# A change to a kernel

A Trainium2 kernel in raw Bass. Each change is traced through the code before it is run; then its result is given, and at the end why.

## The inputs

From the reference program:

~~~python
D_MODEL = 1024
BATCH = 1
SEQ = 256
DEPTH = 1
CHUNK = 128
N_SGU_GROUPS = 8
SGU_WIDTH = D_MODEL
SGU_GROUP_DIM = SGU_WIDTH // N_SGU_GROUPS
N_HEADS = 8
HEAD_DIM = 128
ATTN_WIDTH = N_HEADS * HEAD_DIM
Q_BLOCK = 128
D_FF = -(-8 * D_MODEL // (3 * 256)) * 256
EPS = 1e-6
_IN_SIZES = (SGU_WIDTH, SGU_WIDTH, ATTN_WIDTH, ATTN_WIDTH, ATTN_WIDTH, D_MODEL, D_MODEL, N_HEADS)
IN_WIDTH = sum(_IN_SIZES)
IN_SPLITS = tuple(int(s) for s in np.cumsum(_IN_SIZES)[:-1])
GRID_W = 64
N_MEM = 256
HEAD_DIM_2 = 64
MIX_WIDTH = D_MODEL
POOL_WIDTH = MIX_WIDTH // 4
POOL_WINDOWS = (2, 4, 8, 16)
POOL_GROUP = POOL_WIDTH // len(POOL_WINDOWS)
MLSTM_WIDTH = MIX_WIDTH // 4
MLSTM_HEADS = MLSTM_WIDTH // HEAD_DIM_2
MLSTM_CHUNK = 128
MLSTM_CONV = 5
ATTN_Q_WIDTH = MIX_WIDTH // 2
ATTN_Q_HEADS = ATTN_Q_WIDTH // HEAD_DIM_2
ATTN_KV_HEADS = ATTN_Q_HEADS // 4
ATTN_KV_WIDTH = ATTN_KV_HEADS * HEAD_DIM_2
ROPE_THETA = 10000.0
IN_COLS = sum(IN_SPLITS_2)
CA_HEADS = 4
N_EXPERTS = 16
def setup_inputs(seed=0):
    out = dict(first_inputs(seed))
    for name, value in second_inputs(seed + 1).items():
        if name != "x":
            out[name + "_2"] = value
    return out
def setup_inputs(seed=0):
    import zlib
    import numpy as np
    out = dict(_drawn_inputs(seed))
    spreads = {}
    factors = {'norm_mix_g_2': 2.904,
     'pool_scale_2': 4.181,
     'mlstm_norm_g_2': 6.765,
     'q_norm_g_2': 8.0,
     'k_norm_g_2': 8.0,
     'norm_mem_g_2': 8.0,
     'norm_ffn_g_2': 3.372}
    for name, (base, spread) in spreads.items():
        noise = np.random.default_rng([zlib.crc32(name.encode()), seed]).standard_normal(out[name].shape)
        drawn = base * np.exp(spread * noise) if base else spread * noise
        out[name] = jnp.asarray(drawn.astype(out[name].dtype))
    for name, factor in factors.items():
        out[name] = (out[name] * factor).astype(out[name].dtype)
    return out
~~~

## The kernel

This version passes the check below. Parts that the changes do not touch are left out, as marked.

~~~python
from contextlib import ExitStack
import numpy as np
import concourse.bass as bass
from concourse import mybir
F32 = mybir.dt.float32
F32R = mybir.dt.float32r
ALU = mybir.AluOpType
ACT = mybir.ActivationFunctionType
AX = mybir.AxisListType
P = 128
TOK, D = 256, 1024
TT = TOK // P
KT = D // P
NC = 512
EPS = 1e-6
# ... lines 16 to 26 left out
NE, CAP, EFF = 16, 32, 2048
# ... lines 28 to 35 left out
BODY = 2
# ... lines 37 to 92 left out
def build(nc, A, out):
    ctx = ExitStack()
    with ctx:
# ... lines 96 to 98 left out
        def sig(name):
            if name not in sems:
                sems[name] = ctx.enter_context(nc.semaphore(name))
            return sems[name]
# ... lines 103 to 119 left out
        with ExitStack() as parts:
            for region, width, dt in (("ring", SLOTS * SLOT, F32), ("split", 4 * HALF, F32R), ("big", 3 * TT * D, F32R),
# ... lines 122 to 126 left out
                as_f32r[region] = parts.enter_context(nc.sbuf_tensor(f"{region}_r", [P, width], dt))
# ... lines 128 to 133 left out
        round_r, c_pair, m_pair = (as_f32r[region] for region in ("round", "c_pair", "m_pair"))
# ... lines 135 to 156 left out
        def R(name, w=P, parts=P, off=0):
            return round_r[0:parts, RCOL[name] + off:RCOL[name] + off + w]
        ident = C("ident")
# ... lines 160 to 224 left out
        SS, VV, RR, T_a, T_b = st[:, 0:4], st[:, 4:24], st[:, 24:44], st[:, 44:64], st[:, 64:84]
# ... lines 226 to 252 left out
        psB = ctx.enter_context(nc.psum_tensor("psB", [P, 4, NC], F32))
# ... lines 254 to 263 left out
        def add(name, parts, halves=None, first_only=False):
# ... lines 265 to 279 left out
        def add_cols(name, w, c0, n=NC, halves=None):
# ... lines 281 to 350 left out
        MEAN = (RR[:, 0:2], VV[:, 0:2], power[:, 0:2])
        ROOTS = dict(n1=(R1, VV[:, 0:2], power[:, 0:2]), ln=MEAN, post1=MEAN, n2=MEAN, post2=MEAN, n3=MEAN,
# ... lines 353 to 381 left out
        def _(sp):
            sp.dma_start(ident, A["consts"][:, 0:P]).then_inc(sig("ident_vecs_loaded"), 16)
# ... lines 384 to 409 left out
            def expert_load(n, e=None):
# ... lines 411 to 424 left out
                if s is None:
                    for i, count, dst in SPREAD:
                        c0, c1 = int(i * NC), int((i + count) * NC)
                        sp.dma_start(dst, src[:, c0:c1]).then_inc(expert_signal(n, True), 16)
# ... lines 429 to 453 left out
            sp.wait_ge(sig("rows_normed"), NORMS.index("n5") * TT + TT)
# ... lines 455 to 473 left out
        def _(pe):
# ... lines 475 to 492 left out
            def passes(name, b, xs, tag=None, count=True):
# ... lines 494 to 498 left out
                for j in range(3):
# ... lines 500 to 502 left out
                    def wait_x(k, j=j):
                        if tag and j == 0:
                            pe.wait_ge(sig("xh_ready"), SPLIT_TURNS.index(tag) * 4 + k // 2 + 1)
# ... lines 506 to 548 left out
            def feat_major_wide(ps, name, tag=None):
                for b in range(2):
# ... lines 551 to 557 left out
                    for f in range(2):
# ... lines 559 to 562 left out
                        if tag and b == 0 and f == 0:
                            for i, x_ready in enumerate(("xh_ready", "xl_ready")):
                                for k in range(KT):
                                    pe.wait_ge(sig(x_ready), SPLIT_TURNS.index(tag) * 4 + k // 2 + 1)
                                    pe.matmul(dst[:, i * TOK:(i + 1) * TOK], hi[:, k, fs], HTS[i][:, k, :],
                                              start=(i == 0 and k == 0), stop=False, skip_group_check=True)
                        else:
                            for k in range(KT):
                                pe.matmul(dst, hi[:, k, fs], HTW[:, k, :], start=(k == 0), stop=False, skip_group_check=True)
                        if f == 0:
                            pe.wait_ge(*lo_signal(n))
                        for k in range(KT):
                            ins = pe.matmul(dst[:, 0:TOK], lo[:, k, fs], HTS[0][:, k, :], start=False, stop=(k == KT - 1),
                                            skip_group_check=True)
                    ins.then_inc(sig("piece_used"), 1)
            def keep_warm(spare, n, src=None):
                for _ in range(n):
                    pe.matmul(spare, ident, C("le", spare.shape[1]) if src is None else src, start=True, stop=True)
            def gate_partials(first, n, ps, tag=None):
                for i, x_ready in enumerate(("xh_ready", "xl_ready")):
                    for k in range(KT):
                        c, o = 32 * (k % 4), first + k * n
                        if tag:
                            pe.wait_ge(sig(x_ready), SPLIT_TURNS.index(tag) * 4 + k // 2 + 1)
                        ins = pe.matmul(ps[c:c + 32, 0, 0:TOK], GATE_W[:, o:o + 32], HTS[i][:, k, :].bitcast(F32),
                                        start=(i == 0 and k < 4), stop=(i == 1 and k >= 4), skip_group_check=True)
                return ins
            def transposes(tag, src, made=None, tiles=range(KT)):
                for t in range(TT):
                    if tag == "n1":
                        pe.wait_ge(sig(f"x{t}_loaded"), 16)
                    elif made is None:
                        pe.wait_ge(sig("rows_normed"), NORMS.index(tag) * TT + t + 1)
                    else:
                        pe.wait_ge(sig(made[0]), made[1])
                    for k in tiles:
                        ins = pe.transpose(psB[:, k // 2, (k % 2) * TOK + t * P:(k % 2) * TOK + (t + 1) * P],
                                           src[:, t, k * P:(k + 1) * P], ident)
                        if t == TT - 1 and k % 2 == 1:
                            ins.then_inc(sig("turned"), 1)
            def turn_tile(tag, ps, t, x_ready):
                for k in range(KT):
                    pe.wait_ge(sig(x_ready), 2 * t + k // (KT // 2) + 1)
                    ins = pe.transpose(ps[:, k // 2, (k % 2) * TOK + t * P:(k % 2) * TOK + (t + 1) * P],
                                       X[:, t, k * P:(k + 1) * P], ident)
                    if k % 2 == 1 and t == 1:
                        ins.then_inc(sig("turned"), 1)
            def warm_up(n):
                for _ in range(n):
                    pe.matmul(psA[:, 1, 0:TOK], c_pair[:, 0:P], c_pair[:, :], start=True, stop=True)
# ... lines 613 to 615 left out
            pe.transpose(psA[:, 0, 0:NROW], VROWS, C("ident", NROW, NROW)).then_inc(sig("cols_tr"), 1)
            warm_up(8)
            transposes("n1", X)
            keep_warm(psA[:, 1, 0:P], 4, X[:, 0, 0:P])
# ... lines 620 to 653 left out
            def scores1(grp):
                for b in range(4):
# ... lines 656 to 659 left out
                        pe.wait_ge(sig("c_ready"), 1)
                        pe.wait_ge(sig("k_ready"), 1)
                        pe.wait_ge(sig("q_ready"), 1)
                    else:
                        pe.wait_ge(sig("p1_exp"), 4)
                        pe.wait_ge(sig("k_ready"), 2)
                    for t in range(TT):
# ... lines 667 to 674 stand in the diff
                if grp == 1:
                    pe.wait_ge(sig("pt1_ready"), 1)
                    pe.wait_ge(sig("yb_ready"), 1)
                for b in range(4):
                    h = 4 * grp + b
                    for j in range(3):
                        ins = pe.transpose(psB[:, b, j * P:(j + 1) * P], PB[:, h, j * P:(j + 1) * P], ident)
# ... lines 682 to 768 left out
            upper = [(0, 2, le2[:, hi_t]), (1, 2, C("le")), (1, 3, ler2[:, hi_t]), (0, 3, C("le_rev")), (1, 0, ident), (0, 1, C("anti"))]
            both = [(0, 2, le2, slice(0, TOK)), (1, 3, ler2, slice(0, TOK)), (1, 2, C("le"), hi_t), (0, 3, C("le_rev"), hi_t)]
            lower = [(0, 2, le2[:, lo_t]), (1, 3, ler2[:, lo_t]), (0, 0, ident), (1, 1, C("anti"))]
            for i in range(6):
                if i < 4:
                    t, c, m, cs = both[i]
                    pe.matmul(psB[0:8, 2, cs], GPv[:, t, c, :], m, start=(i == 0), stop=(i == 3), skip_group_check=True)
                    t, c, m = lower[i]
                    pe.matmul(psB[32:40, 0, lo_t], GPv[:, t, c, :], m, start=(i == 0), stop=(i == 3), skip_group_check=True)
                t, c, m = upper[i]
                ins = pe.matmul(psB[64:72, 0, hi_t], GPv[:, t, c, :], m, start=(i == 0), stop=(i == 5), skip_group_check=True)
# ... lines 780 to 782 left out
            for t in range(TT):
                ins = pe.transpose(psB[:, 0, t * P:(t + 1) * P], ROWS4[:, t * P:(t + 1) * P], ident)
            ins.then_inc(sig("tk8_tr"), 1)
            tok_major_split(0, "mvo", rows=(1,))
            def ml_products(pair):
# ... lines 788 to 795 left out
                ins.then_inc(sig("ml_mm"), 1)
            def ml_masks(h):
                ps = ML_SPREAD[h % 2]
                if h >= 2:
                    pe.wait_ge(sig("ex_ready"), 2 * (h - 1))
                for d, mask in enumerate(("neg_lt", "neg_gt")):
                    r = M_PAIR[d]
                    sel = R("sel", P, P, (4 * d + h) * P)
# ... lines 804 to 813 stand in the diff
                for d in range(2):
                    base = d * 130
                    a = AM[h % 2][:, d, :]
                    if d == 0:
                        parts = [(0, [(0, 0)]), (1, [(P, 0), (TOK, 1)])]
                    else:
                        parts = [(0, [(0, 0), (P, 1)]), (1, [(TOK, 1)])]
                    for t, terms in parts:
                        for i, (c0, s) in enumerate(terms):
                            ins = pe.matmul(products[:, base + t * 65:base + (t + 1) * 65], a[:, c0:c0 + P],
# ... lines 824 to 840 left out
            for b in range(2):
                for part in range(2):
                    cs = slice(part * TOK, (part + 1) * TOK)
                    for j, x, w, _ in passes("akvup", b, HTS, count=(part == 0)):
                        for t in range(TT):
                            for k in range(h):
                                ins = pe.matmul(psA[:, 2 + part, t * TOK:(t + 1) * TOK], x[:, b * h + k, t * P:(t + 1) * P], w[:, k, cs],
                                                start=(b == 0 and j == 0 and t == 0 and k == 0), stop=(b == 1 and j == 2 and k == h - 1),
                                                skip_group_check=True)
# ... lines 850 to 855 left out
            for i in range(4):
                for t in range(TT):
                    ins = pe.transpose(psB[:, i // 2, (i % 2) * TOK + t * P:(i % 2) * TOK + (t + 1) * P], RQ[:, t, i, :], ident)
# ... lines 859 to 862 left out
            for i in range(2):
                for s in range(TT):
                    for b in range(2):
                        g = 2 * i + b
                        ins = pe.matmul(psA[64 * b:64 * b + 64, 0, i * TOK:(i + 1) * TOK], UP[:, s, g * 64:(g + 1) * 64], band[:, g, s, :],
                                        start=(s == 0), stop=(s == 1), skip_group_check=True)
            ins.then_inc(sig("pool_mm"), 1)
            pe.wait_ge(sig("rope_ready"), 3)
            for t in range(TT):
                ins = pe.transpose(psB[:, 2, t * P:(t + 1) * P], RQ[:, t, 4, :], ident)
# ... lines 873 to 888 left out
            def at_turn(i):
# ... lines 890 to 892 left out
                for g in range(AT_KV):
                    pe.wait_ge(sig("p2_ready"), 2 * i + g + 1)
                    for t in range(TT):
                        for k in range(2):
                            ins = pe.transpose(psB[:, 2 + g, k * TOK + t * P:k * TOK + (t + 1) * P],
                                               P2[:, 2 * (i % 2) + g, t, k * P:(k + 1) * P], ident)
                    ins.then_inc(sig("pt2_tr"), 1)
            def at_values(i):
                pe.wait_ge(sig("pt2_ready"), 2 * i + 2)
                for k in range(2):
                    for g in range(AT_KV):
                        ins = pe.matmul(psB[64 * g:64 * g + 64, 2, 0:TOK], AV[:, k, g * 64:(g + 1) * 64], PT2[:, g, k, :],
                                        start=(k == 0), stop=(k == 1), skip_group_check=True)
                ins.then_inc(sig("pv2_mm"), 1)
            def merged_plain(k, count, ts=range(TT)):
                w = slot[where["w2a"] % SLOTS].rearrange("p (k n) -> p k n", n=D)[:, 2 + W2_PLAIN.index(k), :]
# ... lines 909 to 914 left out
            def merged_split(k, count, ts=range(TT)):
                name, b, r = W2_SPLIT[k]
                n = pieces[name][b][0]
                w_hi, w_lo = (part[n % 2].rearrange("p (k n) -> p k n", n=D)[:, r, :] for part in (W_HI, W_LO))
# ... lines 919 to 970 left out
            for t in range(TT):
                for i in range(2):
                    ins = pe.transpose(psB[:, 0, i * TOK + t * P:i * TOK + (t + 1) * P], YM[:, t, i * P:(i + 1) * P], ident)
# ... lines 974 to 977 left out
            def turn_last(t, ks):
                for k in ks:
                    ins = pe.transpose(turned_last(t, k // 2)[:, (k % 2) * P:(k % 2 + 1) * P], X[:, t, k * P:(k + 1) * P], ident)
                    if k % 2 == 1:
                        ins.then_inc(sig("turned"), 1)
            def residual_sum(c, t, half):
                sl = slice(half * TOK, (half + 1) * TOK)
                return pe.matmul(psA[:, 2 * c + t, sl], ident, X[:, t, c * NC + sl.start:c * NC + sl.stop], start=(half == 0), stop=(half == 1),
                                 skip_group_check=True)
# ... lines 987 to 999 left out
            def ca_turn(h):
# ... lines 1001 to 1003 left out
                for t in range(TT):
                    for k in range(2):
                        ins = pe.transpose(psA[:, 2 + h % 2, k * TOK + t * P:k * TOK + (t + 1) * P],
                                           P3[:, h, t, k * P:(k + 1) * P], ident)
# ... lines 1008 to 1067 left out
            for k in range(KT):
                wait_h("n5", k, 1)
                j = k % 4
                ins = pe.matmul(psB[32 * j:32 * j + 32, 0, 0:TOK], WR[:, k, :], HT5[:, k, :],
                                start=(k < 4), stop=(k >= 4), skip_group_check=True)
# ... lines 1073 to 1082 left out
            for t in range(TT):
                ins = pe.transpose(psB[0:NE, 1, t * P:(t + 1) * P], AFF[:, t, :], ident)
            ins.then_inc(sig("router_mm"), 1)
            for half in range(2):
                ins = residual_sum(1, 1, half)
            ins.then_inc(sig("sums"), 1)
            keep_warm(psB[:, 3, 0:TOK], 6)
            keep_warm(psB[:, 3, 0:P], 1)
            pe.wait_ge(sig("picks_ready"), 1)
# ... lines 1092 to 1098 stand in the diff
            pe.matmul(psB[:, 1, NE:2 * NE], C("le"), MKT[:, 1, :], start=False, stop=True).then_inc(sig("router_mm"), 1)
            def gather(c0, bank=3, ks=range(KT)):
                for k in ks:
                    for t in range(TT):
# ... lines 1103 to 1109 stand in the diff
            keep_warm(psB[:, 2, 0:TOK], 1)
            def blocks(s):
                return [s[:, i * NC:(i + 1) * NC] for i in range(SLOT // NC)]
            def expert_pair(e=None):
                for q in range(BODY):
                    def expert_slot(j, half=None):
                        n = q * E_SLOTS + j
# ... lines 1117 to 1127 left out
                    for k in range(GU_SLOTS):
                        if end and k > 0:
                            keep_warm(psB[:, 2, 0:TOK], 3)
# ... lines 1131 to 1136 left out
                        for o in range(2):
                            for j in range(4):
                                ins = pe.matmul(psB[32 * j:32 * j + 32, o, :], XC[:, k, :],
                                                w[4 * o + j],
                                                start=(k == 0), stop=(k == GU_SLOTS - 1), skip_group_check=True)
                        ins.then_inc(sig("slot_used"), 1)
                        if k == 3:
# ... lines 1144 to 1146 left out
                            for t in range(TT):
                                ins = pe.matmul(psB[:, 3, t * P:(t + 1) * P], GSC[:, t, :, :].rearrange("p r n -> p (r n)"),
                                                ident, start=True, stop=True)
                            ins.then_inc(sig("e_gc_mm"), 1)
                    if end:
                        keep_warm(psB[:, 2, 0:TOK], 2)
                    pe.wait_ge(sig("e_he"), pair_count(e, BODY, q + 1))
                    pe.wait_ge(sig("e_gc"), pair_count(e, BODY, q + 1))
                    for c in range(4):
                        ins = pe.transpose(psB[:, 3, c * P:(c + 1) * P], HE[:, c * P:(c + 1) * P], ident)
                    ins.then_inc(sig("e_he_tr"), 1)
                    if end:
                        keep_warm(psB[:, 2, 0:TOK], 1)
# ... lines 1160 to 1164 left out
                    for j in range(DN_SLOTS):
                        if end and 0 < j < DN_SLOTS - 1:
                            keep_warm(psB[:, 3, 0:TOK], j)
                        for c2 in range(2):
                            if end and j == DN_SLOTS - 1 and c2 == 1:
                                keep_warm(psB[:, 3, 0:TOK], 2)
                            if c2 == 0 or end and j == DN_SLOTS - 1:
                                w = expert_slot(GU_SLOTS + j, c2 if end and j == DN_SLOTS - 1 else None)
                            for n in range(2):
                                for r in range(2):
                                    c = 2 * c2 + r
                                    g = 2 * n + r
                                    if w[2 * c + n] is None:
                                        for h in range(2):
                                            ins = pe.matmul(psB[32 * g:32 * g + 32, 2, h * TOK:(h + 1) * TOK],
                                                            HTE[:, c, 32 * j:32 * j + 32], SPREAD[h - 2][2],
                                                            start=False, stop=False, skip_group_check=True)
                                        continue
                                    ins = pe.matmul(psB[32 * g:32 * g + 32, 2, :], HTE[:, c, 32 * j:32 * j + 32], w[2 * c + n],
                                                    start=(j == 0 and c2 == 0), stop=(j == DN_SLOTS - 1 and c2 == 1),
                                                    skip_group_check=True)
                        ins.then_inc(sig("slot_used"), 1)
                    pe.wait_ge(sig("e_dn"), pair_count(e, BODY, q + 1))
                    for n, t in LAST_SUMS:
                        pe.matmul(psA[:, 2 * n + t, :], GC[64 * n:64 * n + 64, t, :], DN[64 * n:64 * n + 64, :],
                                  start=False, stop=True, skip_group_check=True).then_inc(sig("sums"), 1)
# ... lines 1191 to 1195 left out
        def _(act):
# ... lines 1197 to 1202 left out
            SQ5 = [XN[:, 0, :], XN[:, 1, 0:NC], XN[:, 1, NC:D]]
            def stream_square(x_ready, i, junk):
                t, c0, n = ((0, 0, D), (1, 0, NC), (1, NC, NC))[i]
                act.wait_ge(sig(x_ready), i + 2)
                a.activation(junk[i], X[:, t, c0:c0 + n], ACT.Square, accum_out=SS[:, i:i + 1]).then_inc(sig("squares"), 1)
# ... lines 1208 to 1222 left out
            def square(tag, src):
                ins = a.activation(XN[:, 0, :], src, ACT.Square, accum_out=SS[:, 0:1])
                ins.then_inc(sig("squares"), 1)
            act.wait_ge(sig("pair_zeroed"), 1)
            a.activation(junkA[:, 0:1], c_pair[:, 0:1].bitcast(F32), ACT.Square)
# ... lines 1228 to 1243 left out
            act.wait_ge(sig("root_ready"), 1)
# ... lines 1245 to 1249 left out
            a.copy(R("ident"), ident).then_inc(sig("consts_rounded"), 1)
# ... lines 1251 to 1343 left out
            for i in range(4):
                a.activation(junkA[:, :], psB[:, i, :], ACT.Square, accum_out=SS[:, i:i + 1]).then_inc(sig("post_squares"), 1)
# ... lines 1346 to 1386 left out
            def ml_exp(h):
                ps = ML_SPREAD[h % 2]
                for d in range(2):
                    act.wait_ge(sig("ml_mm"), 5 * (h // 2) + (d + 1, d + 4)[h % 2])
                    if h >= 2:
                        act.wait_ge(sig("am_ready"), 2 * (h - 2) + d + 1)
                    for s in range(TT):
                        c0, n = ((0, TOK), (TOK, P))[s] if d == 0 else ((0, P), (P, TOK))[s]
# ... lines 1395 to 1511 left out
            tile_copies("n5", 0, HT5)
            stream_square("x4_ready", 1, SQ5)
            tile_copies("n5", 1, HT5)
# ... lines 1515 to 1532 left out
            for i, (c, t) in enumerate(LAST_SUMS):
                act.wait_ge(sig("sums"), 4 * NE - 3 + i + 1)
                a.activation(junkA[:, :], psA[:, 2 * c + t, :], ACT.Square, accum_out=SS[:, i:i + 1]).then_inc(sig("post_squares"), 1)
                act.wait_ge(sig("post_squares"), 8 + i + 1)
            act.wait_ge(sig("root_ready"), list(ROOTS).index("last0") + 1)
# ... lines 1538 to 1542 left out
        def _(pool):
            def root(name):
                dst, src, half = ROOTS[name]
                pool.wait_ge(sig("mean_ready"), list(ROOTS).index(name) + 1)
                nc.gpsimd.tensor_tensor(dst, src, half, ALU.pow).then_inc(sig("root_ready"), 1)
# ... lines 1548 to 1555 left out
            pool.dma_start(gain[:, 0:D], A["sgu_norm_g"].to_broadcast([P, D])).then_inc(sig("gain_loaded"), 16)
# ... lines 1557 to 1559 left out
            pool.dma_start(gain2, A["mix_post_g"].to_broadcast([P, D])).then_inc(sig("gain_loaded"), 16)
            pool.dma_start(brow, A["rows"].to_broadcast([P, NBROW])).then_inc(sig("small_loaded"), 16)
# ... lines 1562 to 1565 left out
            pool.dma_start(gain[:, 0:D], A["ffn_post_g"].to_broadcast([P, D])).then_inc(sig("gain_loaded"), 16)
# ... lines 1567 to 1600 left out
            pool.dma_start(gain[:, 0:D], A["final_norm_g_2"].rearrange("(a n) -> a n", a=1).to_broadcast([P, D])).then_inc(sig("gain_loaded"), 16)
# ... lines 1602 to 1604 left out
        def _(dve):
            v = nc.vector
            chain = [0]
            def link(ins):
                chain[0] += 1
                ins.then_inc(sig("dve_chain"), 1)
                dve.wait_ge(sig("dve_chain"), chain[0])
            def root(ins, name):
                ins.then_inc(sig("mean_ready"), 1)
                dve.wait_ge(sig("root_ready"), list(ROOTS).index(name) + 1)
            def norm_rows(tag):
                link(v.tensor_tensor_reduce(XN[:, 1, :], X[:, 1, :], X[:, 1, :], 1.0, 0.0, ALU.mult, ALU.add, SS[:, 1:2]))
                dve.wait_ge(sig("squares"), NORMS.index(tag) + 1)
                root(v.tensor_scalar(VV[:, 0:2], SS[:, 0:2], 1.0 / D, EPS, ALU.mult, ALU.add), tag)
# ... lines 1619 to 1626 left out
            def operand_lo(tag, row=None, banks=range(4), dst=HTS):
                for b in banks:
                    dve.wait_ge(sig("xh_ready"), SPLIT_TURNS.index(tag) * 4 + b + 1)
# ... lines 1630 to 1637 left out
            def post_norm(n, ps, g, halves, loaded, done_name):
# ... lines 1639 to 1644 left out
                link(v.tensor_tensor(VV[:, 0:2], SS[:, 0:2], SS[:, 2:4], ALU.add))
                root(v.tensor_scalar(VV[:, 0:2], VV[:, 0:2], 1.0 / D, EPS, ALU.mult, ALU.add), f"post{n}")
                for t in range(TT):
                    ins = v.scalar_tensor_tensor(X[:, t, :], XN[:, t, :], RR[:, t:t + 1], X[:, t, :], ALU.mult, ALU.add)
                ins.then_inc(sig(done_name), 1)
                dve.wait_ge(sig(done_name), 1)
            v.memset(c_pair[:, :].bitcast(F32), 0.0).then_inc(sig("pair_zeroed"), 1)
# ... lines 1652 to 1665 left out
            v.tensor_scalar(VV[:, 0:2], SS[:, 0:2], 1.0 / D, EPS, ALU.mult, ALU.add).then_inc(sig("mean_ready"), 1)
            dve.wait_ge(sig("root_ready"), 1)
            for t in range(TT):
                v.tensor_scalar(DG[:, t, :], ident, R1[:, t:t + 1], None, ALU.mult).then_inc(sig("rows_normed"), 1)
            split_lo("vs1")
            dve.wait_ge(sig("consts_loaded"), 16 * 2)
            v.tensor_tensor(WT, WS,
                            C("le").rearrange("p (a t) -> p a t", a=1).to_broadcast([P, H1, P]), ALU.mult).then_inc(sig("wT_ready"), 1)
# ... lines 1674 to 1681 left out
            link(v.tensor_scalar(z, z, bf_col[:, 0:1], None, ALU.add))
# ... lines 1683 to 1691 left out
            root(v.tensor_scalar(VV[:, 0:2], MV[:, :, 1], EPS, None, ALU.add), "ln")
            split_lo("u1", 0)
            dve.wait_ge(sig("gain_loaded"), 16)
            for t in range(TT):
                link(v.scalar_tensor_tensor(VS[:, t, :], VS[:, t, :], MV[:, t, 0:1], gain[:, 0:D], ALU.subtract, ALU.mult))
# ... lines 1697 to 1702 left out
            link(v.tensor_tensor_scan(CN, z, z, 0.0, ALU.add, ALU.max))
            link(v.tensor_copy(c_pair[0:H1, :], CN))
            v.tensor_tensor(c_pair[LO_ROW:PAIR_ROWS, :], CN, c_pair[0:H1, :].bitcast(F32), ALU.subtract).then_inc(sig("c_ready"), 1)
            split_lo("ga0", 0)
            split_lo("ga0", 1)
            for t in range(TT):
                dve.wait_ge(sig("mix_mm"), t + 1)
                dve.wait_ge(sig("u_gelu"), 2)
                for g in range(H1):
                    r = ROW["b_spatial"] + g
                    ya = YA[:, t, g * P:(g + 1) * P]
                    ins = v.scalar_tensor_tensor(ya, psB[:, 2 * t + g // 4, (g % 4) * P:(g % 4 + 1) * P], cols[:, r:r + 1], ya,
                                                 ALU.add, ALU.mult)
# ... lines 1716 to 1723 left out
            per_token = RB.rearrange("p (a n) -> p a n", a=1).to_broadcast([P, 4, TOK])
            for c in range(2):
                dve.wait_ge(sig("part_copied"), c + 1)
                q = QT[:, 4 * c:4 * c + 4, :]
                link(v.tensor_tensor(q, q, (psB, psA)[c][:, :, 0:TOK], ALU.add))
                v.scalar_tensor_tensor(q, q, P ** -0.5, per_token, ALU.mult, ALU.mult).then_inc(sig("q_ready"), 1)
                split_lo(f"k{c}")
            def copy_k(c):
                dve.wait_ge(sig("part_copied"), 2 + c + 1)
                keys = KTt[:, 4 * c:4 * c + 4, :]
                link(v.tensor_tensor(keys, keys, (psB, psA)[c][:, :, 0:TOK], ALU.add))
# ... lines 1735 to 1740 stand in the diff
            def copy_va(c):
                after_slot(dve, f"va{c}")
                for t in range(TT):
                    ins = v.tensor_scalar(VA[:, t, c * NC:(c + 1) * NC], psA[:, 2 * c + t, :], R1[:, t:t + 1], None, ALU.mult)
                ins.then_inc(sig("va_ready"), 1)
            def gated(grp):
                dve.wait_ge(sig("pv1_mm"), grp + 1)
# ... lines 1748 to 1756 left out
                v.tensor_tensor(YA[:, :, sl], YA[:, :, sl], SG[:, :, sl], ALU.add).then_inc(sig("yb_ready"), 1)
# ... lines 1758 to 1782 left out
            for c in range(N_GU):
                ps, hid = (psA, psB)[c % 2], SIL[:, c % 2, :, :]
                dve.wait_ge(sig("silu_ready"), 3 * c + 1)
                v.tensor_tensor(hid, hid, ps[:, 0:2, 0:TOK], ALU.add).then_inc(sig("gate_summed"), 1)
                split_lo(f"gu{c + 1}" if c + 1 < N_GU else "down0", 0)
                dve.wait_ge(sig("silu_ready"), 3 * c + 3)
                link(v.tensor_tensor(UPS, UPS, ps[:, 2:4, 0:TOK], ALU.add))
# ... lines 1790 to 1796 left out
            post_norm(2, psB, gain[:, 0:D], (DOWN_LAST, DOWN_LAST), 3, "x2_ready")
# ... lines 1798 to 1801 left out
            v.tensor_tensor(w, w, g.rearrange("p (k a) -> p k a", a=1).to_broadcast([P, KT, NE]), ALU.mult).then_inc(sig("wr_ready"), 1)
# ... lines 1803 to 1808 left out
            link(v.tensor_tensor(gz, psB[:, 1, 0:32].rearrange("p (t h) -> p t h", t=TT),
                                 gb_bc.rearrange("p (a h) -> p a h", a=1).to_broadcast([P, TT, 16]), ALU.add))
# ... lines 1811 to 1819 left out
            def conv(b):
                dve.wait_ge(sig("first_tap"), b + 1)
                for j in range(1, CONV):
                    for c in (2 * b, 2 * b + 1):
                        r = ROW["mlstm_conv_w_2"] + j * 4 + c
                        ins = v.scalar_tensor_tensor(QM[:, c, :], CQ[:, c, j:j + TOK], cols[:, r:r + 1], QM[:, c, :], ALU.mult, ALU.add)
# ... lines 1826 to 1847 left out
            def ml_decay(h):
                products = ML_PRODUCT[h % 2]
                dve.wait_ge(sig("ml_mm"), 5 * (h // 2) + 3)
# ... lines 1851 to 1885 left out
            for t in (1, 0):
                if t == 0:
                    dve.wait_ge(sig("q2_squares"), 1)
                v.tensor_tensor(QK[:, t, 0:AT_H, :], psA[:, t, :].rearrange("p (h d) -> p h d", d=AT_D),
                                qg_bc.rearrange("p (a d) -> p a d", a=1).to_broadcast([P, AT_H, AT_D]), ALU.mult).then_inc(sig("aq_gained"), 1)
            split_lo("akvup", 1)
            for t in range(TT):
                dve.wait_ge(sig("q2_squares"), t + 1)
                ins = v.tensor_reduce(VV[:, 10 * t:10 * t + AT_H], RQ[:, t, 0:4, :].rearrange("p i (g d) -> p (i g) d", d=AT_D), AX.X, ALU.add)
            ins.then_inc(sig("aq_ready"), 1)
            dve.wait_ge(sig("aq_ready"), 1)
            v.tensor_scalar(VV_T[:, :, 0:AT_H], VV_T[:, :, 0:AT_H], 1.0 / AT_D, EPS, ALU.mult, ALU.add).then_inc(sig("mean_ready"), 1)
            dve.wait_ge(sig("aq_gained"), 2)
            pr = QK[:, 0, 0:AT_H, :].rearrange("p h (n two) -> p h n two", two=2)
            cs = [C(nm, 32).rearrange("p (a n) -> p a n", a=1).to_broadcast([P, AT_H, 32]) for nm in ("cos", "sin")]
# ... lines 1901 to 1904 left out
            for t in range(TT):
                ins = v.tensor_tensor(KK[:, t, :, :], KK[:, t, :, :],
                                      kg_bc.rearrange("p (a d) -> p a d", a=1).to_broadcast([P, AT_KV, AT_D]), ALU.mult)
# ... lines 1908 to 1911 left out
            for t in range(TT):
                ins = v.tensor_reduce(VV[:, 10 * t + AT_H:10 * t + 10], RQ[:, t, 4, :].rearrange("p (g d) -> p g d", d=AT_D), AX.X, ALU.add)
            link(ins)
            v.tensor_scalar(VV_T[:, :, AT_H:10], VV_T[:, :, AT_H:10], 1.0 / AT_D, EPS, ALU.mult, ALU.add).then_inc(sig("mean_ready"), 1)
            for t in range(TT):
                pr = KK[:, t, :, :].rearrange("p h (n two) -> p h n two", two=2)
                cs = [C(nm, 32, P, 32 * t).rearrange("p (a n) -> p a n", a=1).to_broadcast([P, AT_KV, 32]) for nm in ("cos", "sin")]
                keys = [[(RQ[:, t, 4, :].rearrange("p (g n two) -> p g n two", g=2, two=2)[:, :, :, par], lambda a: a)] for par in range(2)]
                rope([pr[:, :, :, i] for i in range(2)], keys[0], keys[1], cs, [RT[:, i, AT_H:10, :] for i in range(2)])
            dve.wait_ge(sig("root_ready"), list(ROOTS).index("q2") + 1)
            link(v.tensor_scalar(RS_T[:, :, 0:AT_H], RS_T[:, :, 0:AT_H], AT_D ** -0.5, None, ALU.mult))
            dve.wait_ge(sig("root_ready"), list(ROOTS).index("k2") + 1)
            dve.wait_ge(sig("rope_ready"), 2)
            for t in range(TT):
                ks = RQ[:, t, 4, :].rearrange("p (h d) -> p h d", d=AT_D)
                ins = v.tensor_tensor(ks, ks, RS[:, 10 * t + 8:10 * t + 10].rearrange("p (h a) -> p h a", a=1).to_broadcast([P, AT_KV, AT_D]), ALU.mult)
# ... lines 1928 to 1947 left out
            def ml_out(step):
# ... lines 1949 to 1958 left out
                elif step == 1:
                    link(v.tensor_tensor(OM16[:, :, 0:64], OM16[:, :, 0:64],
                                         RR[:, 0:16].rearrange("p (a o) -> p a o", o=1).to_broadcast([P, 16, 64]), ALU.mult))
                elif step == 2:
                    for t in range(TT):
                        ins = v.tensor_tensor(YM[:, t, :].rearrange("p (h d) -> p h d", d=64), OM[:, :, 0, t, 0:64], OM[:, :, 1, t, 0:64], ALU.add)
                    link(ins)
                    link(v.tensor_tensor(sq, ey, ey, ALU.mult))
                elif step == 3:
                    link(v.tensor_reduce(MLV[:, 0:8], sq, AX.X, ALU.add))
                    v.tensor_scalar(MLV[:, 0:8], MLV[:, 0:8], 1.0 / ML_D, EPS, ALU.mult, ALU.add).then_inc(sig("mean_ready"), 1)
                elif step == 4:
                    dve.wait_ge(sig("root_ready"), list(ROOTS).index("ml") + 1)
                    link(v.tensor_tensor(ey, ey, RR[:, 0:8].rearrange("p (a o) -> p a o", o=1).to_broadcast([P, 8, 64]), ALU.mult))
                    dve.wait_ge(sig("mvo_ready"), 2)
                    link(v.tensor_tensor(YM, YM, OG, ALU.mult))
                    v.tensor_tensor(YM, YM, mg_bc.rearrange("p (a n) -> p a n", a=1).to_broadcast([P, TT, 256]), ALU.mult).then_inc(sig("ym_ready"), 1)
# ... lines 1976 to 1995 left out
            for k in (2, 3):
                ins = rest(k, 6, psB[:, 0, (k - 2) * TOK:(k - 1) * TOK])
            ins.then_inc(sig("xl_ready"), 1)
            split_lo("wq", 0)
            def tile_copies(tag, t, dst):
                for b in range(1, 4, 2):
# ... lines 2002 to 2011 stand in the diff
                        dve.wait_ge(sig("tile_mm"), c + 1)
                    else:
                        dve.wait_ge(*((sig("tile_mm"), 3) if c == 0 else (sig("piece_used"), pieces["w2b"][1][0] + 1)))
                    sl = slice(c * NC, (c + 1) * NC)
                    v.tensor_tensor(X[:, t, sl], X[:, t, sl], psA[:, 2 * c + t, :], ALU.add).then_inc(sig("x3_ready"), 1)
            operand_lo("n4", ROW["norm_mem_g_2"], dst=HT4)
            residual_root("n4")
# ... lines 2019 to 2042 left out
            for t in range(TT):
                for c in range(2):
                    if 2 * t + c < 3:
                        dve.wait_ge(sig("tile_mm"), 3 + 2 * t + c + 1)
                    else:
                        after_slot(dve, "wo")
                    sl = slice(c * NC, (c + 1) * NC)
# ... lines 2050 to 2058 stand in the diff
            dve.wait_ge(sig("aff_exp"), 1)
            link(v.reciprocal(T_a[:, 4:6], T_b[:, 0:2]))
            v.tensor_tensor(AFF, AFF, T_a[:, 4:6].rearrange("p (t a) -> p t a", a=1).to_broadcast([P, TT, NE]), ALU.mult).then_inc(sig("lg_ready"), 1)
            dve.wait_ge(sig("router_mm"), 3)
            src = psB[0:NE, 1, 0:TOK]
            for r in range(CAP // 8):
                link(v.max(M8[:, :], src))
# ... lines 2066 to 2075 left out
            def select(t0, t1, e0, e1):
                n = (t1 - t0) * (e1 - e0)
                se = SEL[:, t0:t1, e0 * CAP:e1 * CAP].rearrange("p t (e s) -> p (t e) s", s=CAP)
                return v.tensor_tensor(se, POST[:, t0:t1, e0:e1].rearrange("p t (e a) -> p (t e) a", a=1).to_broadcast([P, n, CAP]),
                                       C("iota", CAP).rearrange("p (a s) -> p a s", a=1).to_broadcast([P, n, CAP]), ALU.is_equal)
            select(0, TT, 0, 1).then_inc(sig("sel_ready"), 1)
            ffn_g = cols[:, ROW["norm_ffn_g_2"]:ROW["norm_ffn_g_2"] + KT].rearrange("p (k a) -> p k a", a=1)
            def next_tokens(count, bank=3, ks=slice(0, KT)):
                dve.wait_ge(sig("e_gathered"), count)
                n = ks.stop - ks.start
                return v.tensor_tensor(XC[:, ks, :], psB[:, bank, TOK + ks.start * CAP:TOK + ks.stop * CAP].rearrange("p (k n) -> p k n", k=n),
                                       ffn_g[:, ks, :].to_broadcast([P, n, CAP]), ALU.mult)
# ... lines 2088 to 2093 left out
            for t in range(TT):
                se = SEL[:, t, 0:NE * CAP].rearrange("p (e s) -> p e s", s=CAP)
                ge = GS[:, t, :].rearrange("p (e s) -> p e s", s=CAP)
                link(v.tensor_tensor(ge, se, AFF[:, t, :].rearrange("p (e a) -> p e a", a=1).to_broadcast([P, NE, CAP]), ALU.mult))
            def expert_pair(e=None):
                for q in range(BODY):
                    c0 = pair_count(e, BODY * CAP, q * CAP)
                    for t in range(TT):
                        gs = GS[:, t, c0:c0 + CAP] if e is None else GS[:, t, bass.ds(c0, CAP)]
                        ins = v.tensor_copy(GSC[:, t, :, :], gs.rearrange("p (a s) -> p a s", a=1).to_broadcast([P, 4, CAP]))
# ... lines 2104 to 2119 left out
            for i, (c, t) in enumerate(LAST_SUMS):
                dve.wait_ge(sig("post_squares"), 8 + i + 1)
                if c == 1:
                    link(v.tensor_tensor(VV[:, t:t + 1], SS[:, i - 1:i], SS[:, i:i + 1], ALU.add))
                    v.tensor_scalar(VV[:, t:t + 1], VV[:, t:t + 1], 1.0 / D, EPS, ALU.mult, ALU.add).then_inc(sig("mean_ready"), 1)
# ... lines 2125 to 2129 left out
            dve.wait_ge(sig("root_ready"), list(ROOTS).index("last1") + 1)
# ... lines 2131 to 2145 left out
def kernel(**inputs):
# ... lines 2147 to 2153 left out
    out = nc.dram_tensor("out_0_dram", (1, TOK, D), F32, kind="ExternalOutput").ap()
# ... lines 2155 to 2157 left out
~~~

## The check

Each version is built for the chip and then run in the instruction-level simulator with its race detector on. The run must end, and the outputs must be finite and agree with the reference within bounds. A version can fail by a data race, a semaphore race, a deadlock, NaN or inf, wrong values, a read of memory that it has not written, or a refusal by the build. The simulator fills memory that was never written with NaN and refuses most reads of bytes that still belong to an earlier tile. The race detector takes semaphore waits and drains, with what follows from them, as order. Queue order serves between TensorE's matmuls and transposes, except in the row-tile case below; on another engine it does not order a compute instruction's write after an earlier compute instruction's read, whatever the distance. It also counts as data races, when nothing orders them, two engines on one PSUM bank and 32-partition quadrant, reads included; two matmuls from different row tiles of one tiling mode into one bank and quadrant; and two Pool instructions in which different Q7 cores both read or both write the same 16 partitions, the cores being counted from each operand's start partition. A wait on an engine's compute instruction covers its earlier compute instructions. Most reads of SBUF or PSUM bytes last written under another tensor's name are refused, padding included.

## Change 1, to the kernel above

~~~diff
--- before.py
+++ after.py
@@ -667,8 +667,7 @@
                         n = (t + 1) * P
                         o = t * P
                         pe.matmul(psB[:, b, o:o + n], QT[:, h, t * P:(t + 1) * P], KTt[:, h, 0:n], start=True, stop=False)
-                        pe.matmul(psB[:, b, o:o + n], R("sel", P, P, h * P), c_pair[:, 0:n], start=False, stop=False)
-                        ins = pe.matmul(psB[:, b, o + t * P:o + n], R("ident"), R("neg_gt"), start=False, stop=True)
+                        ins = pe.matmul(psB[:, b, o:o + n], R("sel", P, P, h * P), c_pair[:, 0:n], start=False, stop=True)
                 ins.then_inc(sig("s1_mm"), 1)
             def turn1(grp):
                 pe.wait_ge(sig("p1_exp"), 8)
@@ -804,10 +803,10 @@
                     o = ps[:, d, :]
                     for s in range(TT):
                         c0, j0, n = ((0, 0, TOK), (TOK, P, P))[s] if d == 0 else ((0, 0, P), (P, 0, TOK))[s]
-                        diag = c0 + s * P - j0
-                        pe.matmul(o[:, c0:c0 + n], sel, r[:, j0:j0 + n], start=True, stop=False)
-                        ins = pe.matmul(o[:, diag:diag + P], R("ident"), R(mask), start=False, stop=True)
-                    ins.then_inc(sig("ml_mm"), 1)
+                        pe.matmul(o[:, c0:c0 + n], sel, r[:, j0:j0 + n], start=True, stop=False, skip_group_check=True)
+                    pe.matmul(o.rearrange("p (a n) -> p a n", n=TOK)[:, :, 0:P], R("ident"),
+                              R(mask).rearrange("p (a n) -> p a n", a=1).to_broadcast([P, 2, P]),
+                              start=False, stop=True, skip_group_check=True).then_inc(sig("ml_mm"), 1)
             def ml_values(h):
                 products = ML_PRODUCT[h % 2]
                 pe.wait_ge(sig("am_ready"), 2 * h + 2)
@@ -1092,7 +1091,7 @@
             for t in range(TT):
                 ins = pe.transpose(psB[:, 2, t * NE:(t + 1) * NE], TKW[:, t * P:(t + 1) * P], C("ident", NE, NE))
             ins.then_inc(sig("router_mm"), 1)
-            keep_warm(psB[:, 3, 0:P], 1)
+            keep_warm(psB[:, 3, 0:TOK], 1)
             pe.wait_ge(sig("picks_ready"), 2)
             pe.matmul(psB[:, 1, 0:NE], C("le"), MKT[:, 0, :], start=True, stop=True)
             pe.matmul(psB[:, 1, NE:2 * NE], C("ones"), MKT[:, 0, :], start=True, stop=False)
@@ -1103,7 +1102,7 @@
                         ins = pe.matmul(psB[:, bank, TOK + k * CAP:TOK + (k + 1) * CAP], XN[:, t, k * P:(k + 1) * P],
                                         SEL[:, t, c0:c0 + CAP] if type(c0) is int else SEL[:, t, bass.ds(c0, CAP)], start=(t == 0), stop=(t == 1))
                 ins.then_inc(sig("e_gathered"), 1)
-            keep_warm(psB[:, 3, 0:P], 2)
+            keep_warm(psB[:, 3, 0:TOK], 2)
             pe.wait_ge(sig("rows_normed"), NORMS.index("n5") * TT + TT)
             pe.wait_ge(sig("sel_ready"), 1)
             gather(0, 3, range(0, 2))
@@ -1735,6 +1734,11 @@
                 v.tensor_tensor(keys, keys, per_token, ALU.mult).then_inc(sig("k_ready"), 1)
             def max1(grp):
                 dve.wait_ge(sig("s1_mm"), grp + 1)
+                mask = R("neg_gt").bitcast(F32).rearrange("p (a n) -> p a n", a=1).to_broadcast([P, 4, P])
+                for t in range(TT):
+                    diagonal = psB[:, :, 2 * t * P:(2 * t + 1) * P]
+                    ins = v.tensor_tensor(diagonal, diagonal, mask, ALU.add)
+                link(ins)
                 for t in range(TT):
                     ins = v.tensor_reduce(NM[:, 8 * t + 4 * grp:8 * t + 4 * grp + 4], psB[:, :, t * P:t * P + (t + 1) * P], AX.X, ALU.max, negate=True)
                 ins.then_inc(sig("nm1_ready"), 1)
@@ -2002,10 +2006,13 @@
                     dve.wait_ge(sig("turned"), turn_no(tag, max(b, 3 - 2 * t), t))
                     v.tensor_copy(dst[:, 2 * b:2 * b + 2, t * P:(t + 1) * P],
                                   turned_last(t, b).rearrange("p (k n) -> p k n", k=2)).then_inc(sig("hT_dve"), 1)
-            def residual_root(tag):
+            def residual_mean(tag):
                 dve.wait_ge(sig("squares"), 3 + 3 * (tag == "n5") + 3)
                 link(v.tensor_tensor(SS[:, 1:2], SS[:, 1:2], SS[:, 2:3], ALU.add))
-                root(v.tensor_scalar(VV[:, 0:2], SS[:, 0:2], 1.0 / D, EPS, ALU.mult, ALU.add), tag)
+                v.tensor_scalar(VV[:, 0:2], SS[:, 0:2], 1.0 / D, EPS, ALU.mult, ALU.add).then_inc(sig("mean_ready"), 1)
+            def residual_root(tag):
+                residual_mean(tag)
+                dve.wait_ge(sig("root_ready"), list(ROOTS).index(tag) + 1)
             for t in range(TT):
                 for c in range(2):
                     if t == 0:
@@ -2050,9 +2057,10 @@
                     v.tensor_tensor(X[:, t, sl], X[:, t, sl], psB[:, 2 * c + t, :], ALU.add).then_inc(sig("x4_ready"), 1)
                     if t == 1:
                         tile_copies("n5", c, HT5)
+            residual_mean("n5")
             dve.wait_ge(sig("router_mm"), 1)
             v.tensor_copy(LGP, psB[:, 0, 0:TOK]).then_inc(sig("lg_ready"), 1)
-            residual_root("n5")
+            dve.wait_ge(sig("root_ready"), list(ROOTS).index("n5") + 1)
             dve.wait_ge(sig("router_mm"), 2)
             link(v.tensor_reduce(T_a[:, 0:2], psB[:, 2, 0:2 * NE].rearrange("p (t e) -> p t e", t=TT), AX.X, ALU.max, negate=True))
             v.tensor_tensor(T_a[:, 0:2], T_a[:, 0:2], RR[:, 0:2], ALU.mult).then_inc(sig("lg_ready"), 1)
~~~

### Trace

**Step 1. The hunks in order.**
- (a) `scores1`: the matmul adding `R("neg_gt")` into psB goes. The `sel` matmul now stops the group and carries `s1_mm`.
- (b) `ml_masks`: the two mask matmuls per `d` become one, issued after both `sel` matmuls, with a two-block output and a broadcast moving operand. `ml_mm` is still incremented once per `d`.
- (c), (d) two `keep_warm` calls on psB bank 3 go from width P to width TOK.
- (e) `max1`: two DVE adds of the mask into psB banks 0-3, then a link.
- (f) `residual_root` is split into `residual_mean` plus a wait on `root_ready`.
- (g) for n5, the mean is issued before the `router_mm` wait and the LGP copy, and the root wait comes after them.

**Step 2. Hunks (a) and (e): does the DVE mask the same columns?**
For t=0, o=0 and n=128, so the removed matmul wrote columns 0:128. For t=1, o=128 and n=256, so it wrote `o + t*P : o + n` = 256:384. The DVE's `psB[:, :, 2*t*P:(2*t+1)*P]` gives 0:128 and 256:384, over all four banks. The columns agree. Each scores group finishes (QT with start, then sel) before the next start in its bank, so dropping the third matmul leaves no accumulation outstanding.

**Step 3. Order around the new adds.**
`ins.then_inc(sig("s1_mm"), 1)` stands outside the b loop, so there is one increment per group, on the last matmul of bank 3. `dve.wait_ge(sig("s1_mm"), grp + 1)` therefore covers all four banks. The t=0 and t=1 adds touch disjoint columns. `link(ins)` waits on the second, which covers the first, before `tensor_reduce` reads either. `nm1_ready` then rises after the reduces. The exponentials use NM; their wait is left out, but a reader of NM that follows `nm1_ready` also follows the masks.

**Step 4. Are the operands legal, and is the mask written?**
Each add has one PSUM input and one SBUF input and a 4-byte PSUM output, within the limit of one PSUM tensor input that the Trainium skill's PSUM page sets for VectorE. The mask is `R("neg_gt")` bitcast to F32, the same tensor name as before, as `c_pair[0:H1, :].bitcast(F32)` is read elsewhere. Its writer is among left-out lines. The removed PE matmul read it in this same stretch, with the printed waits standing before the t loop, so any wait that ordered PE's read also precedes the matmul that raises `s1_mm`. No fault appears in the printed lines.

**Step 5. Hunk (b): the geometry.**
For d=0 the trips are (0, 0, 256) and (256, 128, 128). The old diag values are 0 and 256+128-128 = 256. For d=1 they are (0, 0, 128) and (128, 0, 256), with diag 0 and 128+128-0 = 256. The new output `o.rearrange("p (a n) -> p a n", n=TOK)[:, :, 0:P]` covers 0:128 and 256:384. The moving operand, [P, 2, P] with a zero step, streams 256 columns against 256 output columns. The columns are right.

**Step 6. Hunk (b): do the mask matmul's adds find their bits set?**
`o = ps[:, d, :]` splits evenly by TOK=256 and is addressed up to column 384. Columns 0:384 are 1536 bytes; each d row is taken to be one 2 KiB bank, as the [.., 4, NC] shape of psB gives (ML_SPREAD itself is left out). By hand for d=0:
- s=0, `start=True`: clears the bank's bits, writes columns 0:256, sets their bits.
- s=1, `start=True`: by the PSUM page, a first matmul clears the written-bits of the whole 2 KiB bank in the quadrants it writes, whichever bytes it writes. All 128 partitions are written. The bits of 0:256 are now clear, their data remaining; bits 256:384 are set.
- mask, `start=False`: on 256:384 the bits are set, so it adds. On 0:128 the bits are clear, so it overwrites.

Columns 0:128 end as the mask alone, and the `sel` by `r` product is lost. For d=1, s=0 writes 0:128, then s=1 with `start=True` clears the bank and sets 128:384. The mask again overwrites 0:128 and adds on 256:384.

**Step 7. Could anything rescue those columns?**
In the old order each mask matmul came directly after its own `sel` matmul, so its bits were still set; s=1's later clear touched bits only and left finished data. The new order takes that away. `skip_group_check=True` does not change bits. A start flag on only the first `sel` would keep them, but the line reads `start=True` for both s. Elsewhere, `residual_sum` uses `start=(half == 0)` for two halves of one bank, which fits the same rule. So the fault holds for every h and both d.

**Step 8. What follows from the lost term?**
`ml_exp` reads each s block, the s=0 block including 0:128, after `ml_mm`. The row term from M_PAIR is missing for the 128 tokens of those columns, so the exponential is taken of mask plus whatever bias ACT adds. The weights feed AM, then `ml_values`, then YM through `ml_out` and the rest of the output. The values are wrong. Whether the exponential overflows depends on the size of the gate sums and the bias, whose lines are left out; without the row term the argument may grow, so an infinity is possible but not shown.

**Step 9. `ml_mm` counts.**
Before, `ins.then_inc` ran once per d on the last mask matmul; now the single mask matmul carries it, again once per d. The `5 * (h // 2)` waits stay right.

**Step 10. Hunks (c) and (d).**
`C("le", 256)` is already read by `keep_warm(psB[:, 3, 0:TOK], 6)`, and that call already overwrote bank 3 columns 0:256 just earlier. `gather` writes from column TOK upward with its own starts. The bank and quadrants match the old width, so bank conflicts do not change.

**Step 11. Hunks (f) and (g).**
For n4 the sequence is identical. For n5 the wait is `squares` at 9; the last square needs `x4_ready` at 4, which the DVE has raised in the loop above. ACT's remaining order there is partly left out, but no printed line makes those squares wait on the LGP copy. The tensor_scalar follows the linked sum, and RR is read only after the `root_ready` wait. The order of `mean_ready` increments is unchanged, since only the LGP copy was crossed.

**Step 12. Weighing.**
One certain fault stands, on every schedule: the second `start=True` in `ml_masks` clears the bits under columns 0:128, and the merged mask matmul replaces them. No race, hang or refusal is found ahead of it. The expected failure is finite but wrong output, with an overflow in the exponential as the lesser alternative.

Verdict before the run: it gives wrong values (chance of passing: 4 in 100).

### Result

The version produced NaN or inf.

~~~text
NonfiniteError: dt.float32@psA_set+1536:[[2048, 128], [1, 128]]_acted has 7262 nonfinite elements, 44.32373046875%
~~~

## Trying a fix

Step 6 found this fault. The message's `psA_set+1536` over 128 partitions and 128 columns, marked `_acted`, is likely a spread bank's columns 0:128, and 7262 nonfinite elements fit mask-only exponents. The repair must keep the first block's written-bits until the merged mask adds.

~~~diff
--- before.py
+++ after.py
@@ -804,5 +804,5 @@
                     for s in range(TT):
                         c0, j0, n = ((0, 0, TOK), (TOK, P, P))[s] if d == 0 else ((0, 0, P), (P, 0, TOK))[s]
-                        pe.matmul(o[:, c0:c0 + n], sel, r[:, j0:j0 + n], start=True, stop=False, skip_group_check=True)
+                        pe.matmul(o[:, c0:c0 + n], sel, r[:, j0:j0 + n], start=(s == 0), stop=False, skip_group_check=True)
                     pe.matmul(o.rearrange("p (a n) -> p a n", n=TOK)[:, :, 0:P], R("ident"),
                               R(mask).rearrange("p (a n) -> p a n", a=1).to_broadcast([P, 2, P]),
~~~

The s=0 matmul clears the bank's bits and sets its own; the s=1 matmul finds its disjoint columns clear and overwrites them, so the mask adds to both blocks. Counts and tile space stay the same. The remaining risk is a later fault hidden by the stop, such as the earlier n5 mean or the wider warm-up matmuls, but the trace found none there. Chance of passing: 91 in 100.

The patched version passed the check.

The run confirms that the `start` flag of the second `sel` matmul in `ml_masks` was the fault; the patched version was not run on a chip. The patch cures it and keeps the merged mask matmul, giving up no overlap and no part of the change. That the named bank is a spread bank rests on the left-out `ML_SPREAD`, as "likely" grants. The other hunks passed only together, so none is proven alone.

## Why change 1 failed

The PSUM page of the Trainium skill gives the deciding rule: a matmul with `start=True` clears the written-bits of its whole bank in the quadrants it writes and leaves the data. Before the change, each mask matmul directly followed its own `sel` matmul, ahead of the next clear. A chip would lose the product too: the page measured this clearing on trn2, with no error raised.

The trace in hindsight. Steps 6 and 7 reached the cause. Step 12 chose the wrong symptom: "The expected failure is finite but wrong output, with an overflow in the exponential as the lesser alternative." Step 8 had noted that "the argument may grow" and that the bias is unseen, which supports neither ranking firmly.

The printed code gave reasons to weigh overflow higher. `ml_exp` reads these columns after `ml_mm`, the masks' names `neg_lt` and `neg_gt` suggest that about half of the block stays unmasked, and the lost product is the only PSUM term of the exponent there besides the mask. If the bias is one that the row term should balance, losing that term makes NaN or inf the likelier result. The bias and the magnitudes are not printed, so certainty was not available.

To carry over. When accumulating matmuls in one PSUM bank are reordered, replay the written-bits after every `start=True`, including columns it does not write. If the lost addend feeds an exponential, weigh overflow beside finite wrong values, by what the addend balances.
